# A change to a kernel

A Trainium2 kernel in Tile. Each change is traced through the code before it is run; then its result is given, and at the end why.

## The inputs

From the reference program:

~~~python
D_MODEL = 1024
BATCH = 1
SEQ = 2048
DEPTH = 1
CHUNK = 64
MEM_LEN = 256
FOX_HEADS = 8
FOX_HEAD_DIM = 64
FOX_WIDTH = FOX_HEADS * FOX_HEAD_DIM
POOL_WIDTH = D_MODEL - FOX_WIDTH
POOL_WINDOWS = (2, 4, 8, 16)
POOL_GROUPS = len(POOL_WINDOWS)
POOL_GROUP_DIM = POOL_WIDTH // POOL_GROUPS
IN_COLS = 3 * FOX_WIDTH + POOL_WIDTH + FOX_HEADS
MEM_HEADS = 4
MEM_HEAD_DIM = 128
MEM_WIDTH = MEM_HEADS * MEM_HEAD_DIM
D_FF = ((-(-8 * D_MODEL // 3) + 255) // 256) * 256
Q_BLOCK = 128
EPS = 1e-6
kernel_name = "fox_pool_hybrid_encoder"
_drawn_inputs = setup_inputs
def setup_inputs(seed: int = 0) -> dict:
    key = jax.random.key(seed)
    ks = jax.random.split(key, 24)
    f32 = jnp.float32
    D = D_MODEL
    def nrm(k, shape, fan_in):
        return jax.random.normal(k, shape, f32) * (fan_in ** -0.5)
    def gain(k, shape):
        return 1.0 + 0.05 * jax.random.normal(k, shape, f32)
    return {
        "x": jax.random.normal(ks[0], (BATCH, SEQ, D), f32),
        "mem": jax.random.normal(ks[1], (BATCH, MEM_LEN, D), f32),
        "g_mix": gain(ks[2], (DEPTH, D)),
        "w_in": nrm(ks[3], (DEPTH, D, IN_COLS), D),
        "b_forget": 3.0 + 0.5 * jax.random.normal(ks[4], (DEPTH, FOX_HEADS), f32),
        "g_q_fox": gain(ks[5], (DEPTH, FOX_HEAD_DIM)),
        "g_k_fox": gain(ks[6], (DEPTH, FOX_HEAD_DIM)),
        "w_pool": nrm(ks[7], (DEPTH, POOL_GROUPS, POOL_GROUP_DIM, POOL_GROUP_DIM), POOL_GROUP_DIM),
        "pool_scale": gain(ks[8], (DEPTH, POOL_WIDTH)),
        "w_out": nrm(ks[9], (DEPTH, D, D), D),
        "g_mem_q": gain(ks[10], (DEPTH, D)),
        "g_mem_kv": gain(ks[11], (DEPTH, D)),
        "w_mem_q": nrm(ks[12], (DEPTH, D, MEM_WIDTH), D),
        "w_mem_kv": nrm(ks[13], (DEPTH, D, 2 * MEM_WIDTH), D),
        "g_q_mem": gain(ks[14], (DEPTH, MEM_HEAD_DIM)),
        "g_k_mem": gain(ks[15], (DEPTH, MEM_HEAD_DIM)),
        "w_mem_out": nrm(ks[16], (DEPTH, MEM_WIDTH, D), MEM_WIDTH),
        "g_ffn": gain(ks[17], (DEPTH, D)),
        "w_gate_up": nrm(ks[18], (DEPTH, D, 2 * D_FF), D),
        "w_down": nrm(ks[19], (DEPTH, D_FF, D), D_FF),
    }
def setup_inputs(seed=0):
    import zlib
    import numpy as np
    out = dict(_drawn_inputs(seed))
    spreads = {}
    factors = {'g_q_fox': 6.075,
     'g_k_fox': 5.966,
     'g_mem_q': 8.0,
     'g_mem_kv': 8.0,
     'g_q_mem': 8.0,
     'g_k_mem': 8.0,
     'g_ffn': 8.0}
    for name, (base, spread) in spreads.items():
        noise = np.random.default_rng([zlib.crc32(name.encode()), seed]).standard_normal(out[name].shape)
        drawn = base * np.exp(spread * noise) if base else spread * noise
        out[name] = __import__('jax').numpy.asarray(drawn.astype(out[name].dtype))
    for name, factor in factors.items():
        out[name] = (out[name] * factor).astype(out[name].dtype)
    return out
~~~

## The kernel

This version passes the check below. Parts that the changes do not touch are left out, as marked.

~~~python
from contextlib import ExitStack
import concourse.bass as bass
import concourse.tile as tile
from concourse import mybir
from concourse.masks import make_identity
from concourse._compat import with_exitstack
F32 = mybir.dt.float32
F32R = mybir.dt.float32r
AF = mybir.ActivationFunctionType
ALU = mybir.AluOpType
AX = mybir.AxisListType
PSUM = bass.MemoryType.PSUM
DRAM = bass.MemoryType.DRAM
P = 128
S = 2048
D = 1024
KD = D // P
NT = S // P
H = 8
# ... lines 20 to 23 left out
MEM = 256
MH = 4
MW = MH * P
# ... lines 27 to 29 left out
BIG = 3.0e38
# ... lines 31 to 33 left out
def block_kernel(ctx: ExitStack, tc: tile.TileContext, x, xT, memT, cols, rows, w_qkvf, w_p, w_pool, w_out,
# ... lines 35 to 38 left out
    act, dve, pool, pe, sp = nc.scalar, nc.vector, nc.gpsimd, nc.tensor, nc.sync
    def opened(stack, name, bufs=1, **kw):
        return stack.enter_context(tc.tile_pool(name=name, bufs=bufs, reuse_waits="tile", **kw))
    def f(ap):
        return ap.bitcast(F32)
    def sub_hi(lo, src, hi, eng=None):
        (eng or dve).tensor_tensor(out=lo, in0=src, in1=f(hi), op=ALU.subtract)
    def mm3(ps, st, mv, first, last, goes_on=False):
        (sh, sl), (mh, ml) = st, mv
        pe.matmul(ps, lhsT=sh, rhs=mh, start=first, stop=False, skip_group_check=goes_on)
        pe.matmul(ps, lhsT=sh, rhs=ml, start=False, stop=False, skip_group_check=goes_on)
        pe.matmul(ps, lhsT=sl, rhs=mh, start=False, stop=last, skip_group_check=goes_on)
    def rsqrt(outp, ms, inv_n=None):
        if inv_n is not None:
            pool.tensor_scalar(out=ms, in0=ms, scalar1=inv_n, scalar2=EPS, op0=ALU.mult, op1=ALU.add)
        else:
            pool.tensor_scalar(out=ms, in0=ms, scalar1=EPS, scalar2=None, op0=ALU.add)
        n = ms.shape[-1]
        pool.tensor_tensor(out=outp, in0=ms, in1=mhalf[:, :n], op=ALU.pow)
    cst = opened(ctx, "cst")
    dr = opened(ctx, "dr", space=DRAM)
# ... lines 60 to 90 left out
    h1d = [dr.tile([P, D], F32, name=f"h1d{n}") for n in range(NT)]
    h2d = [dr.tile([P, D], F32, name=f"h2d{n}") for n in range(NT)]
    xTk = xT.rearrange("(k p) t -> p k t", p=P)
    B = 256
# ... lines 95 to 114 left out
        tiles = []
# ... lines 116 to 120 left out
    def x_split(tiles, part=None, qs=range(4)):
        for q in qs:
# ... lines 123 to 130 left out
            m, lo = xsl.take(F32R)
# ... lines 132 to 140 left out
        act.activation(hi, raw, AF.Copy, scale=gain)
        dve.scalar_tensor_tensor(out=lo, in0=raw, scalar=gain, in1=f(hi), op0=ALU.mult, op1=ALU.subtract)
    def split(hi, lo, raw, gain=None, eng=None):
        if gain is None:
            act.copy(hi, raw)
            sub_hi(lo, raw, hi, eng)
        else:
            split_gain(hi, lo, raw, gain)
# ... lines 149 to 153 left out
    with ExitStack() as c0:
# ... lines 155 to 164 left out
        def token_rstd(ssp, outp):
            ms = xp.tile([P, 2], F32, tag="ms", name="ms", bufs=2)
# ... lines 167 to 181 left out
        def split_kv(k):
            t_ = slab(k % 3, dt=F32R)
            hi, lo = t_[:, :2 * MW], t_[:, 2 * MW:]
# ... lines 185 to 203 left out
        for k in range(KD):
# ... lines 205 to 210 left out
            for m in range(2):
                ms_ = slice(m * P, (m + 1) * P)
                for a in range(2):
                    as_ = slice(a * MW, (a + 1) * MW)
# ... lines 215 to 231 left out
        mvh, mvl = (t_.rearrange("p (m c) -> p m c", m=2) for t_ in mkv[2:])
        mks, msk = ([zp.tile([P, MH, P], F32, tag="st", name="mks", bufs=4) for _ in range(2)] for _ in range(2))
# ... lines 234 to 239 left out
        def mem_key_norms():
            for m in range(2):
                act.activation(msk[m][:], mks[m][:], AF.Square)
                ms = zp.tile([P, MH], F32, tag="mkms", name="mkms", bufs=2)
# ... lines 244 to 257 left out
        with ExitStack() as c1:
            zpp = opened(xstack, "zpp", space=PSUM)
            def project(i, j, hs, ls, ns, k_outer=False):
                zps = {n: zpp.tile([P, ZB], F32, tag="z", name="zps", bufs=4) for n in ns}
                ts = slice(j * P, (j + 1) * P)
# ... lines 263 to 277 left out
            def normed_heads(i, z):
# ... lines 279 to 288 left out
                ms = zp.tile([P, 2 * H], F32, tag="zms", name="zms", bufs=2)
# ... lines 290 to 304 left out
            def to_heads(i, zr, qs):
                for q in qs:
                    st = zp.tile([P, 4, P], F32, tag="st", name="st", bufs=4)
# ... lines 308 to 323 left out
                w_raw[k] = zp.tile([P, 4, P], F32, tag="st", name="wpr", bufs=4)[:].rearrange("p a c -> p (a c)")
# ... lines 325 to 393 left out
    with xstack:
        wq_ = opened(xstack, "wo_pool", side="right")
        pt = opened(xstack, "pt", side="right")
        def load_split(pl, src, name, eng=None):
            hi = pl.tile([P, 512], F32R, name=name + "h")
            lo = pl.tile([P, 512], F32R, name=name + "l")
            raw = zp.tile([P, 4, P], F32, tag="st", name="wr", bufs=4)
# ... lines 401 to 458 left out
        def out_pool(b, poh, pol):
            for j in range(2):
                i = 2 * b + j
                ts = slice(j * P, (j + 1) * P)
                xr = pt.tile([P, D], F32, tag="xr", name="xr", bufs=4)
                sp.dma_start(xr[:], x[i * P:(i + 1) * P, :])
                for a in range(2):
                    ps = tpp.tile([P, 512], F32, tag="tp", name="oo", bufs=3)
# ... lines 467 to 469 left out
                    as_ = slice(a * 512, (a + 1) * 512)
# ... lines 471 to 502 left out
        with in_order():
            prev, mxs, pos, cum = None, {}, {}, cumulated()
            for n in range(NB + 2):
# ... lines 506 to 528 left out
                if n == NB:
                    lstack.close()
                    hp = opened(hps, "hp")
# ... lines 532 to 545 left out
    def load_cat(i):
        c = hp.tile([P, NT, P], F32R, tag="v", name="v", bufs=2)
        cats[i] = c[:, :NG], c[:, NG:2 * NG], f(c[:, 2 * NG:3 * NG])
        sp.dma_start(cats[i][2], catT[i // 4][:, i % 4 * P:(i % 4 + 1) * P].rearrange("(k p) t -> p k t", p=P))
    def split_cat(i):
        hi, lo, raw = cats[i]
        dve.tensor_copy(hi, raw)
        sub_hi(lo, raw, hi)
    with ExitStack() as c0:
# ... lines 555 to 560 left out
        def later(n, fn):
            due.append([n, fn])
        def tick():
            for e_ in due:
                e_[0] -= 1
            for e_ in [e_ for e_ in due if e_[0] <= 0]:
                due.remove(e_)
                e_[1]()
        def score_items(unit):
# ... lines 570 to 574 left out
            for q in range(4):
# ... lines 576 to 578 left out
                unit["rows"].append(s)
                cm = hp.tile([P, 512], F32, tag="cm", name="cm", bufs=3)
                w_ = (q + 1) * P
                pool.affine_select(out=cm[:, :w_], in_=cb[:, 512 * b:512 * b + w_], pattern=[[-1, w_]],
                                   compare_op=ALU.is_ge, fill=BIG, base=q * P, channel_multiplier=1)
                mx = tpool.tile([P, 5], F32, tag="mx", name="mx", bufs=8)
                for c in range(b + 1):
                    w = min(512, n - 512 * c)
                    wn = max(256, w)
                    cs = slice(512 * c, 512 * c + w)
                    ps = sps.tile([P, 512], F32, tag="s", name="sps", bufs=3)
                    for a, kk in enumerate((kh, kl)):
                        pe.matmul(ps[:, :wn], lhsT=qs[:, i * P:(i + 1) * P], rhs=kk[:, 512 * c:512 * c + wn],
                                  start=(a == 0), stop=(a == 1))
                    dve.tensor_tensor_reduce(out=s[:, cs], in0=ps[:, :w], in1=(cm[:, :w] if c == b else cb[:, cs]),
                                             scale=1.0, scalar=BIG, op0=ALU.add, op1=ALU.min, accum_out=mx[:, c:c + 1])
                    if c == b:
# ... lines 596 to 599 left out
                        def expo(s=s, l=l, q=q, ng=ng, n=n, g=0):
                            w2 = min(1024, n - 1024 * g)
                            sl = slice(1024 * g, 1024 * g + w2)
                            act.activation(s[:, sl], s[:, sl], AF.Exp, bias=ng, scale=-1.0, accum_out=l[:, q, g:g + 1])
# ... lines 604 to 608 left out
        def inverse(unit):
# ... lines 610 to 612 left out
            pool.tensor_tensor(out=li[:], in0=l[:, :, 0], in1=l[:, :, 1], op=ALU.add)
            dve.reciprocal(li[:], li[:])
            sp.dma_start(ld[4 * h + b], li[:])
            later(BACK, lambda: inverse_back(unit))
        def inverse_back(unit):
            h, b = unit["u"]
            unit["lb"] = lbs = tpool.tile([DH, 512], F32, tag="lbs", name="lbs", bufs=3)
            sp.dma_start(lbs[:], ld[4 * h + b].rearrange("t q -> (t q)").partition_broadcast(DH))
        def finish(unit, acc):
            h, b = unit["u"]
            fo = tpool.tile([DH, 512], F32, tag="fo", name="fo", bufs=3)
            act.copy(fo[:], acc[DH:, :])
            dve.tensor_tensor(out=fo[:], in0=acc[:DH, :], in1=fo[:], op=ALU.add)
            later(SCALE, lambda: scale(unit, fo))
        def scale(unit, fo):
# ... lines 628 to 632 left out
        def value_items(unit):
# ... lines 634 to 639 left out
            def weighted(j, qa, ph, pl):
                for pm in (ph, pl):
                    state["n"] += 1
                    pe.matmul(acc[:, qa * P:], lhsT=v[:, j, :], rhs=pm[:, qa * P:], start=state["n"] == 1,
                              stop=state["n"] == 2 * nk)
            def step(flush=False):
                for e_ in list(wait):
                    e_[0] -= 1
                    if e_[0] < 0 or flush:
                        wait.remove(e_)
                        weighted(*e_[1])
            for j in range(nk):
# ... lines 652 to 658 left out
                if qa < q0:
                    for t_ in (ph, pl):
                        pool.memset(f(t_[:, qa * P:q0 * P]), 0.0)
                sl = slice(q0 * P, 512)
                nchunk[0] += 1
                lag = LAG
                if nchunk[0] % SHARE == 0 and 0 < j < nk - 4 and not (h == H - 1 and b >= 2):
                    lag += 2
                    pf = tpool.tile([P, 512], F32, tag="pf", name="pf", bufs=2)
                    act.copy(pf[:], tp[:])
                    pool.tensor_tensor(out=ph[:], in0=pf[:], in1=ones[:, 0:1].to_broadcast([P, 512]), op=ALU.mult)
                    sub_hi(pl[:], pf[:], ph[:], pool)
                else:
                    act.copy(ph[:, sl], tp[:, sl])
                    sub_hi(pl[:, sl], tp[:, sl], ph[:, sl])
                wait.append([lag, (j, qa, ph, pl)])
# ... lines 675 to 681 left out
        units = [dict(u=(h, b)) for h in range(H) for b in range(NT // 4)]
        def halves(pl):
            t_ = [slab(n, pl, F32R) for n in range(4)]
            return [(t_[n // 4][:, n % 4 * 512:(n % 4 + 1) * 512], t_[2 + n // 4][:, n % 4 * 512:(n % 4 + 1) * 512])
                        for n in range(8)]
        def load_w_of():
            parts = halves(hpa)
            for n, (hi, lo) in enumerate(parts):
                wof[n // 2, n % 2] = hi, lo
                def load(n=n, hi=hi, lo=lo):
                    g, a = n // 2, n % 2
                    raw = spool.tile([P, 512], F32, tag="s0", name="wofr", bufs=4)
                    sp.dma_start(raw[:], w_out[g * P:(g + 1) * P, a * 512:(a + 1) * 512])
                    later(14, lambda: split(hi, lo, raw[:], eng=pool))
                later(14 + 4 * n, load)
        def load_w_q():
            parts = halves(hpb)
            for c in range(4):
                raw = spool.tile([P, 1024], F32, tag="s1", name="wqr", bufs=4)
                sp.dma_start(raw[:].rearrange("p (k c) -> p k c", k=2),
                             w_mem_q[c * 2 * P:(c + 1) * 2 * P, :].rearrange("(k p) c -> p k c", p=P))
                for n in range(2 * c, 2 * c + 2):
                    wq[n] = hi, lo = parts[n]
                    job = lambda hi=hi, lo=lo, n=n, v=raw[:, n % 2 * 512:(n % 2 + 1) * 512]: \
                          split(hi, lo, v, g_mem_q[:, n:n + 1])
                    if n < 4:
                        later(6 + 4 * n, job)
                    else:
                        rest.append(job)
        def all_scores():
            for un in units:
# ... lines 713 to 717 left out
                elif h + 1 == H and b == 2:
# ... lines 719 to 745 left out
    def turn(bank, src, n, hi, lo, gain=None):
        for q in range(0, n, 4):
            tp = bank()
            for e_ in range(4):
                pe.transpose(tp[:, e_], src[:, q + e_], ident[:])
            if gain is None:
                act.copy(hi(q), tp[:])
                sub_hi(lo(q), tp[:], hi(q))
            else:
                act.activation(hi(q), tp[:], AF.Copy, scale=gain)
                dve.scalar_tensor_tensor(out=lo(q), in0=tp[:], scalar=gain, in1=f(hi(q)), op0=ALU.mult,
                                         op1=ALU.subtract)
    FT = 512
    hTd = [dr.tile([KD, P, FT], F32, name=f"hTd{n}") for n in range(S // FT)]
    actd = [[dr.tile([P, FT], F32, name=f"act{t}b{n}") for n in range(S // FT)] for t in range(NF)]
    SLABS = ("x11", "x12", "s2", "s1")
    NK = NF // 2
    wsum = [{f"t{n}": dr.tile([P, FT], F32, name=f"wt{n}k{k}") for n in range(1, 5)} for k in range(NK)]
    act_sum = [[{f"s{n}": dr.tile([P, FT], F32, name=f"as{n}k{k}p{p_}") for n in range(1, 5)} for k in range(NK)]
               for p_ in range(2)]
    late_d = {op: [dr.tile([P, FT], F32, name=f"{op}d{j}") for j in range(4)] for op in ("s3", "s4")}
    ops = {}
    def slab_op(op):
        n = SLABS.index(op)
        hi, lo = (slab(2 * (n % 2) + c, (hpa, hpb)[n // 2], F32R) for c in range(2))
        ops[op] = [(hi[:, j * FT:(j + 1) * FT], lo[:, j * FT:(j + 1) * FT]) for j in range(4)]
    def token_ops(ps_, j, raw, names, eng=dve):
        x11, x12, x21, x22 = raw
        for n, x_ in enumerate(raw):
            sp.dma_start(x_, hTd[2 * ps_ + n // 2][j + 4 * (n % 2)])
        tt = lambda o, p_, q_, op, e_=dve: e_.tensor_tensor(out=o, in0=p_, in1=q_, op=op)
        def put(nm, v):
            if nm in names:
                split(*ops[nm][j], v)
            elif nm in late_d:
                pool.dma_start(late_d[nm][j][:], v)
        put("x11", x11)
        put("x12", x12)
        put("x22", x22)
        tt(x22, x21, x22, ALU.add)
        tt(x21, x11, x21, ALU.subtract, eng)
        yield
        tt(x11, x22, x11, ALU.subtract)
        put("s2", x11)
        put("s1", x22)
        put("s3", x21)
        tt(x12, x12, x11, ALU.subtract, eng)
        put("s4", x12)
        yield
    LATE = 4
    def turn_normed(i, q, hn, tp, st):
        for e_ in range(4):
            pe.transpose(tp[:, e_], hn[:, e_ * P:(e_ + 1) * P], ident[:])
        dve.tensor_tensor(out=st[:], in0=tp[:], in1=gffn[:, q:q + 4].unsqueeze(2).to_broadcast([P, 4, P]), op=ALU.mult)
        pool.dma_start(hTd[i // 4][q:q + 4, :, i % 4 * P:(i % 4 + 1) * P].rearrange("k p t -> p k t"), st[:])
    def raw_in_v(j):
        v = hp.tile([P, 4, FT], F32, tag="v", name="xraw", bufs=2)
        return [v[:, n] for n in range(4)]
    places = []
    def word_pair():
        if not places:
            places.extend(range(8))
        t_ = pair_place(places.pop(0))
        return t_[:, 0], t_[:, 1]
    def weights_raw(t, pl, tag):
        raw = pl.tile([P, KD, 2, P], F32, tag=tag, name="graw", bufs=2 if tag == "v" else 1)
        sp.dma_start(raw[:], w_gu[t].rearrange("p (k a c) -> p k a c", k=KD, a=2))
        return raw
    def weight_ops(raw):
        b = {(kh, a): raw[:, 4 * kh:4 * kh + 4, a] for kh in range(2) for a in range(2)}
        quad = lambda v: v.rearrange("p (k c) -> p k c", k=4)
        sum_ = lambda n: quad(hp.tile([P, FT], F32, tag="cm", name=n, bufs=3)[:])
        w = {}
        def put(nm, v):
            w[nm] = hi, lo = word_pair()
            split(quad(hi), quad(lo), v)
        sub = lambda o, p_, q_: dve.tensor_tensor(out=o, in0=p_, in1=q_, op=ALU.subtract)
        put("b11", b[0, 0])
        put("b21", b[1, 0])
        t1 = sum_("t1")
        sub(t1, b[0, 1], b[0, 0])
        t2 = sum_("t2")
        sub(t2, b[1, 1], t1)
        put("t2", t2)
        put("t1", t1)
        sub(b[0, 1], b[1, 1], b[0, 1])
        put("t3", b[0, 1])
        sub(b[1, 0], b[1, 0], t2)
        put("t4", b[1, 0])
        put("b22", b[1, 1])
        return w
    wwp = opened(hps, "wwp")
    wdp = opened(hps, "wdp")
    last_pair = []
    def pair_place(n):
        return (last_pair[0] if n == 7 else wwp).tile([P, 2, 512], F32R, tag=f"ww{n}", name=f"ww{n}", bufs=1)
    with ExitStack() as c0:
        ptp = opened(c0, "ptp")
        h1p = opened(c0, "h1p")
        w4 = opened(c0, "w4")
# ... lines 846 to 852 stand in the diff
        def load_tile(i):
            h1s[i] = h1t(i)
            for c in (i, i + 1):
                if c < NT and c not in cats:
                    load_cat(c)
                    split_cat(c)
        def out_fox(i, a):
            h1, (hi, lo, _) = h1s[i], cats[i]
            ps = bigp.tile([P, 512], F32, tag="mm", name="mmps", bufs=2)
            for g in range(NG):
# ... lines 863 to 868 stand in the diff
            junk = ptp.tile([P, D], F32, tag="pm", name="junk", bufs=2)
            ms = tk.tile([P, 1], F32, tag="hms", name="hms", bufs=2)
            act.activation(junk[:], h1[:], AF.Square, scale=1.0 / 32.0, accum_out=ms[:])
            r = tk.tile([P, 1], F32, tag="hr", name="hr", bufs=3)
            rsqrt(r[:], ms[:])
            hT = wdp.tile([P, 2, KD, P], F32R, tag="wd", name="hT", bufs=1)
            hTh, hTl = hT[:, 0], hT[:, 1]
            transposed(h1[:].rearrange("p (k d) -> p k d", k=KD), KD, lambda q: hTh[:, q:q + 4],
                       lambda q: hTl[:, q:q + 4])
            return r, hTh, hTl
        def query_norm(r, hTh, hTl):
            ps = bigp.tile([P, 512], F32, tag="mm", name="mmps", bufs=2)
            for k in range(KD):
                mm3(ps[:], (hTh[:, k], hTl[:, k]), wq[k], k == 0, k == KD - 1)
            mq = hp.tile([P, MH, P], F32, tag="cm", name="mq", bufs=3)
            act.activation(mq[:].rearrange("p h d -> p (h d)"), ps[:], AF.Copy, scale=r[:])
            sq = hp.tile([P, MH, P], F32, tag="cm", name="mqsq", bufs=3)
            act.activation(sq[:], mq[:], AF.Square)
            ms4 = tk.tile([P, MH], F32, tag="ms4", name="ms4", bufs=2)
            dve.tensor_reduce(out=ms4[:], in_=sq[:], axis=AX.X, op=ALU.add)
            r4 = tk.tile([P, MH], F32, tag="r4", name="r4", bufs=2)
            rsqrt(r4[:], ms4[:], 1.0 / P)
            pool.tensor_tensor(out=mq[:], in0=mq[:], in1=r4[:].unsqueeze(2).to_broadcast([P, MH, P]), op=ALU.mult)
            return mq
        def query_t(mq):
            mqt = pair_place(4)[:].rearrange("p a (h t) -> p a h t", h=MH)
            mqh, mql = mqt[:, 0], mqt[:, 1]
            transposed(mq[:], MH, lambda q: mqh, lambda q: mql, gqm[:])
            return mqh, mql
        def softmax(mqh, mql):
            sc = bigp.tile([P, MH, MEM], F32, tag="sc", name="scps", bufs=1)
            for h in range(MH):
                mm3(sc[:, h], (mqh[:, h], mql[:, h]), (mkh[:, h], mkl[:, h]), True, True)
            ng = tk.tile([P, MH], F32, tag="ng4", name="ng4", bufs=2)
            dve.tensor_reduce(out=ng[:], in_=sc[:], axis=AX.X, op=ALU.max, negate=True)
            pm = ptp.tile([P, MH, MEM], F32, tag="pm", name="pm", bufs=2)
            l4 = tk.tile([P, MH], F32, tag="l4", name="l4", bufs=2)
            for h in range(MH):
                act.activation(pm[:, h], sc[:, h], AF.Exp, bias=ng[:, h:h + 1], scale=1.0, accum_out=l4[:, h:h + 1])
            dve.reciprocal(l4[:], l4[:])
            pool.tensor_tensor(out=pm[:], in0=pm[:], in1=l4[:].unsqueeze(2).to_broadcast([P, MH, MEM]), op=ALU.mult)
            return pm
        def weights_tm(pm, pTh, pTl, j):
            ts = slice(j * P, (j + 1) * P)
# ... lines 913 to 949 stand in the diff
            for q in range(0, KD, 4):
                turn_normed(i, q, hn[:, q * P:(q + 4) * P], bigp.tile([P, 4, P], F32, tag="tp", name="tp2", bufs=2),
                            hp.tile([P, 4, P], F32, tag="cm", name="hst", bufs=3))
        def token_steps():
            for j in range(4):
                yield from token_ops(0, j, raw_in_v(j), SLABS)
        todo = token_steps()
        tokens = lambda n: [next(todo, None) for _ in range(n)]
        with in_order(EN.SP):
            qd, mqd, qtd, pmd, pts, mod = {}, {}, {}, {}, {}, {}
            for n in range(2):
                load_tile(n)
                for a in range(2):
                    out_fox(n, a)
            qd[0] = query(h1s[0])
# ... lines 965 to 976 stand in the diff
                    load_tile(i)
                    if not ahead:
                        for a in range(2):
                            out_fox(i, a)
                if n < 2:
# ... lines 982 to 996 stand in the diff
                if n == NT:
                    head_raw = weights_raw(0, wdp, "wd")
                if n >= NT - 1:
                    tokens(1)
                i = n - 1
                if 0 <= i < NT:
                    pmd[i] = softmax(*qtd.pop(i))
                i = n - 2
                if 0 <= i < NT:
                    if i % 2 == 0:
                        pts[i // 2] = [ptp.tile([P, MH, 2, B], F32R, tag=t, name=t, bufs=1) for t in ("pTh", "pTl")]
# ... lines 1008 to 1041 stand in the diff
        last_pair.append(fb)
        temp = lambda n: fb.tile([P, FT], F32, tag="t", name=n, bufs=14)[:]
        bank = lambda n: fps.tile([P, FT], F32, tag=f"bk{n}", name=f"bk{n}", bufs=1)[:]
        OPS = ("x11", "x12", "s2", "s1", "s3", "s4", "x22")
        def late_ops():
            for op in ("s4", "s3", "x22"):
                ops[op] = [tuple(fb.tile([P, FT], F32R, tag=f"{op}{c}{j}", name=f"{op}{c}{j}", bufs=1)[:]
                                 for c in "hl") for j in range(4)]
        def load_late(op):
            late_raw[op] = [temp("xr") for _ in range(4)]
            for j in range(4):
                sp.dma_start(late_raw[op][j], hTd[1][j + 4] if op == "x22" else late_d[op][j][:])
        def put_late(op):
            for j in range(4):
                split(*ops[op][j], late_raw[op][j])
        late_raw = {}
        def late_tile(i):
            halves = [temp("h2") for _ in range(2)]
            ms = fb.tile([P, 2], F32, tag="fms", name="fms", bufs=2)
            for a, hv in enumerate(halves):
                sp.dma_start(hv, h2d[i][:, a * FT:(a + 1) * FT])
                act.activation(bank(6 + a), hv, AF.Square, scale=1.0 / 32.0, accum_out=ms[:, a:a + 1])
            pool.tensor_tensor(out=ms[:, 0:1], in0=ms[:, 0:1], in1=ms[:, 1:2], op=ALU.add)
            r = fb.tile([P, 1], F32, tag="fr", name="fr", bufs=2)
            rsqrt(r[:], ms[:, 0:1])
            for hv in halves:
                act.activation(hv, hv, AF.Copy, scale=r[:])
            def turn_(a):
                turn_normed(i, 4 * a, halves[a], bank(6 + a).rearrange("p (k t) -> p k t", k=4),
                            fb.tile([P, 4, P], F32, tag="hst", name="hst", bufs=1))
            return turn_
        def down_sums(k):
            raw = down_raw.pop(k)
            b11, b12, b21, b22 = (raw[:, n] for n in range(4))
            sub = lambda o, p_, q_: pool.tensor_tensor(out=o, in0=p_, in1=q_, op=ALU.subtract)
            t3 = temp("t3")
            sub(t3, b22, b12)
            sub(b12, b12, b11)
            sub(b22, b22, b12)
            sub(b21, b21, b22)
            for nm, v in (("t3", t3), ("t1", b12), ("t2", b22), ("t4", b21)):
                pool.dma_start(wsum[k][nm][:], v)
        down_raw = {}
        def load_down(k):
            down_raw[k] = raw = wdp.tile([P, 4, FT], F32, tag="wd", name="wdr", bufs=1)
            for c in range(2):
                sp.dma_start(raw[:, 2 * c:2 * c + 2],
                             w_down[:, (2 * k + c) * P:(2 * k + c + 1) * P, :].rearrange("a p c -> p a c"))
        def act_sums(ps_, k, blocks, names):
            to = lambda nm: act_sum[ps_][k][nm]
            for nm in names:
                p_, q_, op = dict(s3=("a11", "a21", ALU.subtract), s1=("a21", "a22", ALU.add),
                                  s2=("s1", "a11", ALU.subtract), s4=("a12", "s2", ALU.subtract))[nm]
                blocks[nm] = temp(nm)
                pool.tensor_tensor(out=blocks[nm], in0=blocks[p_], in1=blocks[q_], op=op)
                pool.dma_start(to(nm)[:], blocks[nm])
        def product(ps, wop, xop, first):
            for j in range(4):
                cs = slice(j * P, (j + 1) * P)
                mm3(ps, (wop[0][:, cs], wop[1][:, cs]), ops_now[xop][j], first and j == 0, j == 3, not first)
        def gate_up(ps_, between, follow, head, turned=0):
            prev = None
            blocks = {}
            for t in range(NF + 1):
                cur = None
                if t < NF:
                    for job in between.get((t, 0), ()):
                        job()
                    w = head if t == 0 and head else weight_ops(weights_raw(t, hp, "v"))
                    for job in between.get((t, 1), ()):
                        job()
                    a, b, c = (bank(3 * ((t + turned) % 2) + n) for n in range(3))
                    cur = dict(t=t, w=w, a=a, b=b)
                    product(a, w["b11"], "x11", True)
                    s1 = temp("s1")
                    act.copy(s1, a)
                    for job in between.get((t, 2), ()):
                        job()
                else:
                    next(follow)
                if prev:
                    k, odd = divmod(prev["t"], 2)
                    product(prev["a"], prev["w"]["t4"], "x22", False)
                    g1 = temp("g1")
                    act.activation(g1, prev["a"], AF.Silu)
                    dve.tensor_tensor(out=prev["s3"], in0=prev["s3"], in1=g1, op=ALU.mult)
                    blocks["a22" if odd else "a21"] = prev["s3"]
                    pool.dma_start(actd[prev["t"]][2 * ps_ + 1][:], prev["s3"])
                    if odd:
                        act_sums(ps_, k, blocks, ("s1", "s2"))
                if cur:
                    product(c, w["b21"], "x12", True)
                    dve.tensor_tensor(out=s1, in0=c, in1=s1, op=ALU.add)
                    act.activation(s1, s1, AF.Silu)
                    cur["s1"] = s1
                else:
                    next(follow)
                if prev:
                    product(prev["b"], prev["w"]["b22"], "s4", False)
                    dve.tensor_tensor(out=prev["s2"], in0=prev["b"], in1=prev["s2"], op=ALU.add)
                    dve.tensor_tensor(out=prev["s2"], in0=prev["s2"], in1=prev["s1"], op=ALU.mult)
                    blocks["a12" if odd else "a11"] = prev["s2"]
                    pool.dma_start(actd[prev["t"]][2 * ps_][:], prev["s2"])
                    act_sums(ps_, k, blocks, ("s4",) if odd else ("s3",))
                if cur:
                    product(a, w["t2"], "s2", False)
                    cur["s2"] = temp("s2")
                    act.copy(cur["s2"], a)
                    for job in between.get((t, 3), ()):
                        job()
                    product(b, w["t1"], "s1", True)
                    product(a, w["t3"], "s3", False)
                    cur["s3"] = temp("s3")
                    act.copy(cur["s3"], a)
                    dve.tensor_tensor(out=cur["s3"], in0=b, in1=cur["s3"], op=ALU.add)
                prev = cur
        def down(ps_, between):
            X, Y = ((0, 1, 2, 6), (3, 4, 5, 7))[::1 if ps_ == 0 else -1]
            wd = lambda a, odd: lambda k: w_down[a, (2 * k + odd) * P:(2 * k + odd + 1) * P, :]
            ad = lambda half, odd: lambda k: actd[2 * k + odd][2 * ps_ + half][:]
            ws = lambda nm: lambda k: wsum[k][nm][:]
            as_ = lambda nm: lambda k: act_sum[ps_][k][nm][:]
            products = ((ad(0, 0), wd(0, 0), X, True, "11"), (ad(0, 1), wd(0, 1), Y, True, "11"),
                        (as_("s2"), ws("t2"), X, False, "12"), (as_("s1"), ws("t1"), Y, True, "22"),
                        (as_("s3"), ws("t3"), X, False, "22"), (as_("s4"), wd(1, 1), Y, False, "12"),
                        (ad(1, 1), ws("t4"), X, False, "21"))
            outs = {}
            step, raw = 0, None
            for n, (xs, wsrc, banks, begins, to) in enumerate(products):
                ps = [bank(m) for m in banks] if begins else held[banks]
                if begins:
                    held = {**(held if n else {}), banks: ps}
                last = n == len(products) - 1
                place = lambda j: (slice((4 * (2 * ps_ + int(to[0]) - 1) + j) * P, (4 * (2 * ps_ + int(to[0]) - 1) + j + 1) * P),
                                   slice((int(to[1]) - 1) * FT, int(to[1]) * FT))
                def part(j, k, x, w):
                    mm3(ps[j], (x[0][:, j * P:(j + 1) * P], x[1][:, j * P:(j + 1) * P]), w,
                        begins and k == 0, k == NK - 1, not begins)
                def residual(j):
                    o = temp("o")
                    rows_, cs = place(j)
                    sp.dma_start(o, h2d[rows_.start // P][:, cs])
                    return o
                def take(j, fresh):
                    o = outs[to][j]
                    dve.tensor_tensor(out=o, in0=ps[j], in1=o, op=ALU.add)
                    if not fresh or to == "21":
                        rows_, cs = place(j)
# ... lines 1190 to 1192 left out
                for k in range(NK):
                    for job in between.get(step, ()):
                        job()
                    if step % 2 == 0:
                        raw = hp.tile([P, 4, FT], F32, tag="v", name="draw", bufs=2)
                    m = 2 * (step % 2)
                    x, w = word_pair(), word_pair()
                    sp.dma_start(raw[:, m], xs(k))
                    sp.dma_start(raw[:, m + 1], wsrc(k))
                    split(*x, raw[:, m])
                    split(*w, raw[:, m + 1])
# ... lines 1204 to 1219 left out
        with in_order(EN.SP):
            for op in ("s3", "x22", "s4"):
# ... lines 1222 to 1224 left out
            early = {(0, 2): [lambda: put_late("s3")], (0, 3): [lambda: put_late("x22")], (1, 1): [lambda: put_late("s4")]}
            for n in range(LATE):
                early[4 + 2 * n, 1] = [lambda n=n: turns.update({n: late_tile(NT - LATE + n)})]
                for a in range(2):
                    early.setdefault((5 + 2 * n + a, 1 - a), []).append(lambda n=n, a=a: turns[n](a))
            for k in range(NK):
                early.setdefault((2 * k, 1), []).append(lambda k=k: load_down(k))
                early.setdefault((2 * k + 1, 1), []).append(lambda k=k: down_sums(k))
            def next_ops(j):
# ... lines 1234 to 1238 left out
                for _ in token_ops(1, j, [raw[:, n] for n in range(4)], OPS):
                    pass
            for ps_ in range(2):
# ... lines 1242 to 1244 left out
                for _ in after:
                    pass
def _laid_out(inp):
# ... lines 1248 to 1260 left out
    arr = {
# ... lines 1262 to 1266 left out
        "w_mem_kv": a["w_mem_kv"][0], "w_mem_out": a["w_mem_out"][0],
# ... lines 1268 to 1272 left out
def kernel(**inputs):
# ... lines 1274 to 1277 left out
    for name, a in _laid_out(inputs).items():
        arrays[f"in_{name}_dram"] = a
        args.append(nc.dram_tensor(f"in_{name}_dram", a.shape, mybir.dt.from_np(a.dtype), kind="ExternalInput").ap())
    args.append(nc.dram_tensor("out_0_dram", (S, D), F32, kind="ExternalOutput").ap())
# ... lines 1282 to 1284 left out
    return r.results[0]["out_0_dram"].reshape(1, S, D)
~~~

## The check

Each version is built for the chip and then run in the instruction-level simulator with its race detector on. The run must end, and the outputs must be finite and agree with the reference within bounds. A version can fail by a data race, a semaphore race, a deadlock, NaN or inf, wrong values, a read of memory that it has not written, or a refusal by the build. The simulator fills memory that was never written with NaN and refuses most reads of bytes that still belong to an earlier tile. Tile gives a tile its slot at its first write; tiles of one tag take their slots in the order in which the code first writes them, while other ready work may be reordered; a deadlock over slots is found when the kernel is built.

## Change 1, to the kernel above

~~~diff
--- before.py
+++ after.py
@@ -846,7 +846,7 @@
         tk = opened(c0, "tk")
         bigp = opened(c0, "bigp", space=PSUM)
         def h1t(i):
-            h1 = h1p.tile([P, D], F32, tag="h1", name="h1", bufs=6)
+            h1 = h1p.tile([P, D], F32, tag="h1", name="h1", bufs=3)
             sp.dma_start(h1[:], h1d[i][:])
             return h1
         h1s = {}
@@ -863,6 +863,8 @@
                 mm3(ps[:], (hi[:, g], lo[:, g]), wof[g, a], g == 0, g == NG - 1)
             as_ = slice(a * 512, (a + 1) * 512)
             dve.tensor_tensor(out=h1[:, as_], in0=ps[:], in1=h1[:, as_], op=ALU.add)
+            if a == 1:
+                pool.dma_start(h1d[i][:], h1[:])
         def transposed(src, n, hi, lo, gain=None):
             turn(lambda: bigp.tile([P, 4, P], F32, tag="tp", name="tp2", bufs=2), src, n, hi, lo, gain)
         def query(h1):
@@ -913,37 +915,124 @@
             transposed(pm[:].rearrange("p h (m t) -> p (h m) t", m=2), 2 * MH,
                        lambda q: pTh[:].rearrange("p h m t -> p (h m) t")[:, q:q + 4, ts],
                        lambda q: pTl[:].rearrange("p h m t -> p (h m) t")[:, q:q + 4, ts])
+        HELD, SENT = ("b11", "t2", "t3"), ("b21", "t1", "b22", "t4")
+        wmd = {op: dr.tile([P, 2, 2, 512], F32, name=f"wm{op}d") for op in SENT}
+        wm = {op: w4.tile([P, 2, 2, 512], F32R, name=f"wm{op}") for op in HELD}
+        def mem_out_weights(c):
+            (b11, b12), (b21, b22) = ([t_[:, a] for a in range(2)] for t_ in (
+                wwp.tile([P, 2, 512], F32, tag=f"ww{5 + n}", name=f"wmr{n}", bufs=1) for n in range(2)))
+            for n, raw in enumerate(((b11, b12), (b21, b22))):
+                for a in range(2):
+                    sp.dma_start(raw[a], w_mem_out[(2 * n + c) * P:(2 * n + c + 1) * P, a * 512:(a + 1) * 512])
+            sub = lambda o, p_, q_: dve.tensor_tensor(out=o, in0=p_, in1=q_, op=ALU.subtract)
+            def put(op, v):
+                if op in HELD:
+                    split(wm[op][:, c, 0], wm[op][:, c, 1], v)
+                else:
+                    o = w4.tile([P, 2, 2, 512], F32R, tag="wms", name="wmo", bufs=1)
+                    split(o[:, 0, 0], o[:, 0, 1], v)
+                    pool.dma_start(wmd[op][:, c], f(o[:, 0]))
+            put("b11", b11)
+            put("b21", b21)
+            put("b22", b22)
+            sub(b11, b12, b11)
+            put("t1", b11)
+            sub(b12, b22, b12)
+            put("t3", b12)
+            sub(b22, b22, b11)
+            put("t2", b22)
+            sub(b21, b21, b22)
+            put("t4", b21)
         def mem_values(pTh, pTl):
-            moh, mol = (pair_place(n)[:].rearrange("p a (h t) -> p (a h) t", t=B) for n in (5, 6))
-            for h2 in range(2):
-                mo = bigp.tile([P, 2, B], F32, tag="mo", name="mops", bufs=2)
-                for e_ in range(2):
-                    h = 2 * h2 + e_
-                    hs_ = slice(h * P, (h + 1) * P)
-                    for m in range(2):
-                        mm3(mo[:, e_], (mvh[:, m, hs_], mvl[:, m, hs_]), (pTh[:, h, m], pTl[:, h, m]), m == 0, m == 1)
-                act.copy(moh[:, 2 * h2:2 * h2 + 2], mo[:])
-                sub_hi(mol[:, 2 * h2:2 * h2 + 2], mo[:], moh[:, 2 * h2:2 * h2 + 2])
-            return moh, mol
-        def mem_out(i, h1, mo, a):
-            ts = slice((i % 2) * P, (i % 2 + 1) * P)
-            as_ = slice(a * 512, (a + 1) * 512)
-            ps = bigp.tile([P, 512], F32, tag="mm", name="mmps", bufs=2)
-            for k in range(MH):
-                mm3(ps[:], (mo[0][:, k, ts], mo[1][:, k, ts]), (wm[k, a][0][:], wm[k, a][1][:]),
-                    k == 0, k == MH - 1)
-            dve.tensor_tensor(out=h1[:, as_], in0=ps[:], in1=h1[:, as_], op=ALU.add)
-            if a == 1:
-                pool.dma_start(h2d[i][:], h1[:])
-                if i >= NT - LATE:
-                    return
-                hn = ptp.tile([P, D], F32, tag="pm", name="hn", bufs=2)
-                ms = tk.tile([P, 1], F32, tag="fms", name="fms", bufs=2)
-                act.activation(hn[:], h1[:], AF.Square, scale=1.0 / 32.0, accum_out=ms[:])
-                r = tk.tile([P, 1], F32, tag="fr", name="fr", bufs=2)
-                rsqrt(r[:], ms[:])
-                act.activation(hn[:], h1[:], AF.Copy, scale=r[:])
-                hns[i] = hn
+            mo = bigp.tile([P, MH, B], F32, tag="sc", name="mops", bufs=1)
+            raw = wwp.tile([P, MH, B], F32, tag="ww6", name="mo", bufs=1)
+            for h in range(MH):
+                hs_ = slice(h * P, (h + 1) * P)
+                for m in range(2):
+                    mm3(mo[:, h], (mvh[:, m, hs_], mvl[:, m, hs_]), (pTh[:, h, m], pTl[:, h, m]), m == 0, m == 1)
+                if h % 2:
+                    act.copy(raw[:, h - 1:h + 1], mo[:, h - 1:h + 1])
+            return raw
+        STEPS = ((("x11", "b11", 0, True, (0, 0)), ("x12", "b21", 1, True, (0, 0))),
+                 (("s2", "t2", 0, False, (0, 1)), ("s1", "t1", 1, True, (1, 1))),
+                 (("s3", "t3", 0, False, (1, 1)), ("s4", "b22", 1, False, (0, 1))),
+                 (("x22", "t4", 0, False, (1, 0)),))
+        pairs = {}
+        def sent_place():
+            t_ = w4.tile([P, 2, 2, 512], F32R, tag="wms", name="wms", bufs=1)
+            return [t_[:, c, e_] for c in range(2) for e_ in range(2)]
+        def load_sent(op, place=None):
+            t_ = place or sent_place()
+            for n in range(4):
+                sp.dma_start(f(t_[n]), wmd[op][:, n // 2, n % 2])
+            wm_now[op] = t_
+        wm_now = {}
+        def wm_part(op, c):
+            if op in HELD:
+                return wm[op][:, c, 0], wm[op][:, c, 1]
+            return wm_now[op][2 * c], wm_now[op][2 * c + 1]
+        def mem_ops(r, n):
+            p_ = pairs[r]
+            raw = p_["raw"]
+            x11, x12, x21, x22 = (raw[:, 2 * k:2 * k + 2, t * P:(t + 1) * P] for t in range(2) for k in range(2))
+            t_ = (pair_place(5) if n % 2 == 0 else w4.tile([P, 2, 512], F32R, tag="xop", name="xop", bufs=1))[:]
+            t_ = t_.rearrange("p c (e k t) -> p c e k t", e=2, k=2)
+            tt = lambda o, a, b, op: dve.tensor_tensor(out=o, in0=a, in1=b, op=op)
+            names = [st[0] for st in STEPS[n]]
+            def put(nm, v):
+                e_ = names.index(nm)
+                p_[nm] = t_[:, 0, e_], t_[:, 1, e_]
+                split(*p_[nm], v)
+            if n == 0:
+                put("x11", x11)
+                put("x12", x12)
+            elif n == 1:
+                p_["s"] = sm = tk.tile([P, 2, P], F32, tag="sm", name="sm", bufs=1)[:]
+                tt(sm, x21, x22, ALU.add)
+                put("s1", sm)
+                tt(sm, sm, x11, ALU.subtract)
+                put("s2", sm)
+            elif n == 2:
+                tt(x21, x11, x21, ALU.subtract)
+                put("s3", x21)
+                tt(x12, x12, p_["s"], ALU.subtract)
+                put("s4", x12)
+            else:
+                put("x22", x22)
+        def residuals(r, tag="res", bufs=2):
+            pairs[r] = p_ = {}
+            p_["o"] = []
+            for t in range(2):
+                o = h1p.tile([P, D], F32, tag=tag, name="res", bufs=bufs)
+                sp.dma_start(o[:], h1d[2 * r + t][:])
+                p_["o"].append(o)
+        def mem_out(r, n, sent=True):
+            p_ = pairs[r]
+            for x_, w_, bk, begins, (t, a) in STEPS[n]:
+                if begins:
+                    p_[bk] = bigp.tile([P, 512], F32, tag=f"mb{bk}", name=f"mb{bk}", bufs=1)
+                ps = p_[bk]
+                for c in range(2):
+                    mm3(ps[:], (p_[x_][0][:, c], p_[x_][1][:, c]), wm_part(w_, c), begins and c == 0, c == 1, not begins)
+                o = p_["o"][t][:, a * 512:(a + 1) * 512]
+                dve.tensor_tensor(out=o, in0=ps[:], in1=o, op=ALU.add)
+            if sent:
+                if n < 3:
+                    mem_ops(r, n + 1)
+                load_sent(SENT[(n + 1) % 4])
+            if n >= 2:
+                mem_done(2 * r + n - 2, p_["o"][n - 2])
+        def mem_done(i, h1):
+            pool.dma_start(h2d[i][:], h1[:])
+            if i >= NT - LATE:
+                return
+            hn = ptp.tile([P, D], F32, tag="pm", name="hn", bufs=2)
+            ms = tk.tile([P, 1], F32, tag="fms", name="fms", bufs=2)
+            act.activation(hn[:], h1[:], AF.Square, scale=1.0 / 32.0, accum_out=ms[:])
+            r = tk.tile([P, 1], F32, tag="fr", name="fr", bufs=2)
+            rsqrt(r[:], ms[:])
+            act.activation(hn[:], h1[:], AF.Copy, scale=r[:])
+            hns[i] = hn
         hns = {}
         def ffn_turn(i):
             hn = hns.pop(i)
@@ -965,12 +1054,16 @@
             mkv = [pair_place(n)[:].rearrange("p a c -> p (a c)") for n in range(4)]
             mkh, mkl = (t_.rearrange("p (h m) -> p h m", h=MH) for t_ in mkv[:2])
             mvh, mvl = (t_.rearrange("p (m c) -> p m c", m=2) for t_ in mkv[2:])
-            wm = {}
             for n in range(NT + 1):
                 if n < NT:
                     mqd[n] = query_norm(*qd.pop(n))
-                if n - 5 in hns and n < NT:
-                    ffn_turn(n - 5)
+                if n - 6 in hns:
+                    ffn_turn(n - 6)
+                r, odd = divmod(n - 4, 2)
+                if r >= 0 and not odd:
+                    residuals(r)
+                    pairs[r]["raw"] = mem_values(*pts.pop(r))
+                    mem_ops(r, 0)
                 ahead = n < 4
                 i = n + 2 if ahead else n + 1
                 if i < NT and i not in h1s:
@@ -982,15 +1075,9 @@
                     for e_ in range(2 * n, 2 * n + 2):
                         sp.dma_start(f(mkv[e_]), mkvd[e_])
                 elif n < 4:
-                    for h in range(2 * n - 4, 2 * n - 2):
-                        for a in range(2):
-                            wm[h, a] = hi, lo = [w4.tile([P, 512], F32R, name=f"wm{h}{a}{c}") for c in "hl"]
-                            raw = hp.tile([P, 512], F32, tag="cm", name="wmr", bufs=3)
-                            sp.dma_start(raw[:], w_mem_out[h * P:(h + 1) * P, a * 512:(a + 1) * 512])
-                            split(hi[:], lo[:], raw[:])
-                i = n - 3
-                if i % 2 == 1 and 0 <= i < NT:
-                    mod[i // 2] = mem_values(*pts.pop(i // 2))
+                    mem_out_weights(n - 2)
+                    if n == 3:
+                        load_sent("b21")
                 if n == NT - 1:
                     for op in SLABS:
                         slab_op(op)
@@ -1008,34 +1095,40 @@
                     weights_tm(pmd.pop(i), *pts[i // 2], i % 2)
                 if n >= NT - 1:
                     tokens(1)
-                i = n - 4
                 if ahead:
                     out_fox(n + 2, 0)
-                elif i < NT:
-                    mem_out(i, h1s[i], mod[i // 2], 0)
+                else:
+                    mem_out(r, 2 * odd)
                 if n + 1 < NT:
-                    qd[n + 1] = query(h1s[n + 1])
+                    qd[n + 1] = query(h1s.pop(n + 1))
                 if ahead:
                     out_fox(n + 2, 1)
-                elif i < NT:
-                    mem_out(i, h1s.pop(i), mod[i // 2], 1)
+                else:
+                    mem_out(r, 2 * odd + 1)
                 if n < NT:
                     qtd[n] = query_t(mqd.pop(n))
                 if n >= NT - 1:
                     tokens(1)
-            out_mem = lambda i, a: mem_out(i, h1s[i], mod[i // 2], a)
-            out_mem(NT - 3, 0)
+            R = NT // 2 - 1
+            mem_out(R - 1, 2)
             tokens(1)
-            weights_tm(pmd.pop(NT - 1), *pts[NT // 2 - 1], 1)
-            out_mem(NT - 3, 1)
+            weights_tm(pmd.pop(NT - 1), *pts[R], 1)
+            mem_out(R - 1, 3)
             ffn_turn(NT - 5)
-            mod[NT // 2 - 1] = mem_values(*pts.pop(NT // 2 - 1))
+            residuals(R, "h1", 3)
+            pt_ = [ptp.tile([P, 2, 512], F32R, tag="pm", name="wms", bufs=2) for _ in range(2)]
+            load_sent("t1", [t_[:, e_] for t_ in pt_ for e_ in range(2)])
+            pairs[R]["raw"] = mem_values(*pts.pop(R))
+            for n in range(4):
+                mem_ops(R, n)
+            for op, t in (("b22", "pTh"), ("t4", "pTl")):
+                t_ = ptp.tile([P, MH, 2, B], F32R, tag=t, name=t, bufs=1)[:].rearrange("p h m t -> p h (m t)")
+                load_sent(op, [t_[:, e_] for e_ in range(4)])
             tokens(1)
             places.extend((0, 1, 2, 3, 4, 5, 6, 7))
             head = weight_ops(head_raw)
-            for i in range(NT - 2, NT):
-                for a in range(2):
-                    out_mem(i, a)
+            for n in range(4):
+                mem_out(R, n, False)
     with hps, ExitStack() as c0:
         fb = opened(c0, "ffb")
         fps = opened(c0, "fps", space=PSUM)
~~~

### Trace

1. The hunks in order.
   - `h1` goes from `bufs=6` to `bufs=3`.
   - `out_fox` stores each finished tile to `h1d[i]`.
   - `mem_out_weights` builds seven Strassen-Winograd weight blocks: three held in `w4`, four sent to DRAM `wmd` through tag `wms`.
   - `mem_values` uses PSUM tag `sc` and SBUF tag `ww6`. Tag `mo` goes; `mb0` and `mb1` arrive.
   - `mem_ops` uses `ww5`, `xop` and `sm`; `residuals` uses `res`; `mem_out` is staged and `mem_done` makes `hn`.
   - The loop moves `ffn_turn` to `n - 6`, pops `h1s` at `query`, and reworks the tail to place sent weights in `pm`, `pTh` and `pTl`.

2. Algebra. The weights are t1=b12-b11, t3=b22-b12, t2=b22-t1, t4=b21-t2. In-place order: `sub(b11, b12, b11)` follows `put("b11")`; `b12` becomes t3 after t1 is made; `b22` is put before it becomes t2; `b21` is put before it becomes t4. The operands are s1=x21+x22, s2=s1-x11, s3=x11-x21, s4=x12-s2.
   - Bank 0 runs P1, P1+s2t2, +s3t3, +x22t4.
   - Bank 1 runs x12b21, then restarts at s1t1, then +s4b22.
   - C11=P1+P2. C12=(P1+P6)+(P5+P3). C22=P5+(P1+P6+P7). C21 is the last value of bank 0.
   
   All four match, and `b21-t2` has the sign for an addition. Tile t=0 is complete after step 2 and t=1 after step 3, as `mem_done(2 * r + n - 2, ...)` assumes.

3. Indices. `raw[:, 2k:2k+2, t*P:(t+1)*P]` gives x11, x12 for t=0 and x21, x22 for t=1. Block c of half k is head 2k+c, and the weight rows are `(2 * n + c) * P`; these agree. Each stationary operand is [128,128] and each moving one [128,512]. `s1` and `s2` find their slots through `names.index`, so their put order does not matter.

4. PSUM. Tags are mm 2, tp 2, sc one tile of 4 KiB (2 banks), mb0 1, mb1 1: 8 banks. The old count was 2+2+2+2=8. In `mo`, heads 0 and 1 share a bank, and head 1's start clears bits after head 0's group has finished. The Trainium skill's PSUM page says only bits are cleared, not data, so head 0's values survive until the copy at `h % 2`. In `mb0`, later steps pass start=False; no other start touches that bank, so bits set at step 0 persist and the sums add. The VectorE reads between are of a tracked tile.

5. SBUF. `h1` saves 12 KiB; `res` adds 8; `w4` goes from 16×2=32 to 24+8+4=36; `sm` adds 1. Net growth is 1 KiB per partition. The full total cannot be formed with the pool openings left out.

6. Sent weights. `load_sent("b21")` is issued at n=3 after `mem_out_weights(1)`. Step 0 uses b21, then `SENT[1]`=t1 loads; step 1 uses t1, then b22; step 2, then t4; step 3, then b21. Each is the operand that the next step names. Both c halves of `wmd` are written at n=2 and n=3 before any read, and these are tile-tracked DRAM. Every element of the reloaded 2×2×512 is written.

7. `h1` with three slots. At n=0 tiles 1 and 2 are live; at n=3 tile 5 loads while 4 is live. `h1s[5]` is still present at n=4, so nothing reloads; tile 6 loads at n=5. Two live tiles plus one finishing fit. `residuals(r)` at n=4+2r reads `h1d[2r]` and `h1d[2r+1]`, stored iterations earlier.

8. Pipeline indices. At n=4 `pts.pop(0)` holds columns from i=0 (n=2) and i=1 (n=3). At n=16 `pts.pop(6)` holds i=12 (n=14) and i=13 (n=15). The tail does steps 2 and 3 of r=6, then r=7. `hn[10]` and `hn[11]` are made at n=15; 10 is turned at n=16 and 11 in the tail; 12 and above return early.

9. Tag `pm` has two slots, and now two `hn` come in one iteration. Can it deadlock? At n=7, `pm[6]` and `hn[2]` fill both, and `junk` of `query(8)` must precede `hn[3]`. It waits for the turn of `hn[2]` at n=8. That turn's `hst` in `cm` follows `mq[8]`, which needs `r[8]` and so `junk`. That looks like a cycle. However, `hn[2]` is released by its eight transposes, which need two `tp` tiles, not `hst`. Both `tp` slots come free: `query(8)`'s transposes need `h1` and not `junk`, and `query_t(7)` needs `mq[7]`, not the stalled `junk`. So transposes, then `junk`, `r[8]`, `mq[8]`, `hst`.
   Next `hn[3]` takes the slot that `junk` leaves, and `pm[7]` takes that of `pm[6]`, whose eight transposes again fit two `tp` tiles. `junk` of `query(9)` waits for `hn[3]`'s turn at n=9, by the same route.

10. Step 9 needs ScalarE to run `query(8)`'s copies ahead of the stalled `junk`. Does `in_order(EN.SP)` forbid it? Its definition is left out. In the passing tail, `weight_ops(head_raw)` precedes four `out_mem` calls in code. Its t4 goes to `ww5`, held by `moh` until all four groups' matmuls end, while group 3 needs an `mm` bank freed by a VectorE add coded after t4's subtract. Strict VectorE order would have deadlocked, so VectorE, and likely ScalarE, are not held in code order; SP is the engine named.

11. Tail. `mem_ops(R, 2)` writes a new `ww5` before the code that reads the first one. It waits for step 0's matmuls, which need b21 in `wms` and the first `ww5`. `mem_ops(R, 3)` takes `xop` after step 1, which needs step 0's adds and t1. The head's t4 takes `ww5` after step 2. Its b22 takes `ww6` once x22 has been read. The chain runs forward with reordering as in step 10. SP order: the t1 load waits for `hn[11]` and `pm[15]`; b22 and t4 wait for `mem_values(R)`; none of those needs a later SP load. `residuals(R, "h1", 3)` takes two of three slots once tiles 13 to 15 retire.

12. SP elsewhere: `residuals(2)` at n=8 waits for `hn[3]` to read its residual tile. That waits for `junk` and the transposes of `hn[2]`, which depend on no SP load issued after it. No cycle.

13. Operands: sent weights are F32R written by `split`, stored and reloaded as F32 bits, as `mkv` is. Each VectorE add has at most one PSUM input. GpSimd receives only SBUF-to-DRAM stores. No dtype cast occurs in any SP DMA.

14. Weighing. Values, coverage and banks close. The riskiest new accesses are the double `hn` in `pm` and the early `ww5` rewrite in the tail; the two-tile `tp` turn and the reordering shown in step 10 close them. What remains is 1 KiB of growth against an unseen total and the unseen `in_order`. The forecast is a pass.

Verdict before the run: it passes the check (chance of passing: 80 in 100).

### Result

The version passed the check.

## Why change 1 passed

A near version deadlocked:

~~~text
DeadlockException: Deadlock detected!
Tile ww6_15606 (needed by I-15607, InstTensorCopy from kernel.py::145) is waiting for a slot of tag 'ww6' (without tag= or offset=, a tile's tag is its name) of pool 'wwp' (bufs=1); all of that tag's slots are held by mo_15532.
Tile ww5_15648 (needed by I-15650, InstTensorCopy from kernel.py::145) is waiting for a slot of tag 'ww5' (without tag= or offset=, a tile's tag is its name) of pool 'wwp' (bufs=1); all of that tag's slots are held by ww5_15603.
If the tiles on a line above must be live at the same time, raise bufs= for their tag or give some of them another tag.
  line 1374, in kernel: with tile.TileContext(nc) as tc:
~~~

From that version to this one:

~~~diff
--- before.py
+++ after.py
@@ -1017,7 +1017,7 @@
                 o = p_["o"][t][:, a * 512:(a + 1) * 512]
                 dve.tensor_tensor(out=o, in0=ps[:], in1=o, op=ALU.add)
-            if n < 3:
-                mem_ops(r, n + 1)
             if sent:
+                if n < 3:
+                    mem_ops(r, n + 1)
                 load_sent(SENT[(n + 1) % 4])
             if n >= 2:
@@ -1120,5 +1120,6 @@
             load_sent("t1", [t_[:, e_] for t_ in pt_ for e_ in range(2)])
             pairs[R]["raw"] = mem_values(*pts.pop(R))
-            mem_ops(R, 0)
+            for n in range(4):
+                mem_ops(R, n)
             for op, t in (("b22", "pTh"), ("t4", "pTl")):
                 t_ = ptp.tile([P, MH, 2, B], F32R, tag=t, name=t, bufs=1)[:].rearrange("p h m t -> p h (m t)")
~~~

The tail is the fragile place. `head = weight_ops(head_raw)` first writes tiles of tags `ww0` to `ww6`, one slot each, with t4 in `ww5` and b22 in `ww6`. These are used only in `gate_up`, coded after the last `mem_out`. The last pair also needs `ww6` for its raw `mo`, and `ww5` for the operands of steps 0 and 2. By the stated Tile rule, tiles of one tag are first written in code order.

`for n in range(4): mem_ops(R, n)` stands before `head`. Both `ww5` tiles therefore precede the head's, and every read of `mo` does too. The second `ww5` waits only for the matmuls of step 0, whose b21 is already requested. Moving the call under `if sent:` stops `mem_out(R, n, False)` from repeating it.

In the near version only `mem_ops(R, 0)` stood before the head. The message shows the result: `ww6_15606`, likely the head's b22, waits for `mo_15532`. `ww5_15648`, likely from `mem_ops(R, 2)`, waits for `ww5_15603`, likely the head's t4. The raw `mo` cannot go before `mem_ops` 2 and 3 have read it, and the head's t4 is read only in `gate_up`, which is coded after the whole tail and multiplies it with x22 tiles of a pool, `ffb`, opened after the tail's pools are closed, likely on their bytes. That closes the cycle while building.

On a chip. No chip run of this version is shown, and a pass in the simulator leaves that open.

The trace in hindsight. The forecast was right. Step 11 decided it: it follows `ww5` through step 0, step 2 and the head's t4, and `ww6` from x22 to b22. Step 13 is false in "GpSimd receives only SBUF-to-DRAM stores": `mem_done` calls `rsqrt`, which issues `pool.tensor_scalar` and a `pool.tensor_tensor` with `pow`; their operands are in SBUF. The sums of steps 4 and 5 recount to 8 banks and 1 KiB of growth. Steps 5 and 10 rested on left-out lines, the pool total and `in_order`, step 10 by inference from the old tail. The result settles both doubts for the build, and the two-`hn` question of step 9.

To carry over. When work on a tag with one slot is split into stages, list that tag's first writes in code order across the tail, and check that no later phase's long-lived tile comes before a stage's tile.
